# A change to a kernel

A Trainium2 kernel in raw Bass. Each change is traced through the code before it is run; then its result is given, and at the end why.

## The inputs

From the reference program:

~~~python
D_MODEL = 1024
BATCH = 1
SEQ = 512
DEPTH = 2
DEC_BATCH = 8
DEC_SEQ = 8
PAST_LEN = 4096
PAGE_SIZE = 128
POOL_WINDOWS = (2, 4, 8, 16)
POOL_GROUPS = 4
POOL_GW = D_MODEL // 16
POOL_W = POOL_GROUPS * POOL_GW
POOL_KEEP = max(POOL_WINDOWS) - 1
MLA_HEADS = 8
QK_NOPE = D_MODEL // 16
QK_ROPE = D_MODEL // 32
V_HEAD = D_MODEL // 16
Q_LORA = 3 * D_MODEL // 8
KV_LORA = D_MODEL // 4
ROPE_THETA = 10000.0
MLA_SCALE = (QK_NOPE + QK_ROPE) ** -0.5
Q_BLOCK = 128
GM_CHUNK = 128
GM_GROUPS = 4
GM_GC = D_MODEL // 16
GM_W = GM_GROUPS * GM_GC
D_FF = ((8 * D_MODEL // 3 + 255) // 256) * 256
CONV_W = 3
N_GATES = 3
IN_SIZES = (POOL_W, Q_LORA, KV_LORA, QK_ROPE, GM_W, GM_W, N_GATES * D_MODEL)
IN_COLS = sum(IN_SIZES)
IN_SPLITS = tuple(int(v) for v in np.cumsum(IN_SIZES)[:-1])
ALPHA = (2.0 * DEPTH) ** 0.25
BETA = (8.0 * DEPTH) ** -0.25
RMS_EPS = 1e-6
LN_EPS = 1e-5
kernel_name = "hybrid_pool_mla_gmlp_deepnorm_step"
~~~

The reference program's inputs, by name, type and shape:

~~~text
x_prompt: float32 [1, 512, 1024]
x_sample: float32 [8, 8, 1024]
cache_ckv: float32 [2, 320, 128, 256]
cache_kpe: float32 [2, 320, 128, 32]
state_pool: float32 [2, 8, 15, 256]
state_ffn: float32 [2, 8, 2, 5632]
page_table: int32 [8, 32]
w_in: float32 [2, 1024, 4512]
pool_w: float32 [2, 4, 64, 64]
pool_scale: float32 [2, 256]
w_pool_out: float32 [2, 256, 1024]
q_norm_g: float32 [2, 384]
w_uq: float32 [2, 384, 768]
kv_norm_g: float32 [2, 256]
w_uk: float32 [2, 256, 8, 64]
w_uv: float32 [2, 256, 8, 64]
w_mla_out: float32 [2, 512, 1024]
v_norm_g: float32 [2, 256]
v_norm_b: float32 [2, 256]
w_spatial: float32 [2, 4, 128, 128]
b_spatial: float32 [2, 4, 128]
w_gmlp_out: float32 [2, 256, 1024]
w_out: float32 [2, 1024, 1024]
ln1_g: float32 [2, 1024]
ln1_b: float32 [2, 1024]
w_up: float32 [2, 1024, 5632]
conv_w: float32 [2, 3, 5632]
conv_b: float32 [2, 5632]
w_down: float32 [2, 2816, 1024]
ln2_g: float32 [2, 1024]
ln2_b: float32 [2, 1024]
~~~

## The kernel

This version passes the check below. Parts that the changes do not touch are left out, as marked.

~~~python
from contextlib import ExitStack
import concourse.bass as bass
from concourse import mybir
F32 = mybir.dt.float32
F32R = mybir.dt.float32r
I32 = mybir.dt.int32
ALU = mybir.AluOpType
ACT = mybir.ActivationFunctionType
AX = mybir.AxisListType
P = 128
D = 1024
DT = D // P
SEQ = 512
DB, DS = 8, 8
NS = DB * DS
T = SEQ + NS
HT = T // 2
DEPTH = 2
PAGES = 32
WINDOWS = (2, 4, 8, 16)
KEEP = max(WINDOWS) - 1
HEADS, NOPE, ROPE, VH = 8, 64, 32, 64
QL, KL = 384, 256
QT, KT = QL // P, KL // P
FF = 2816
FT = FF // P
FH = FT // 2
SCALE = float((NOPE + ROPE) ** -0.5)
ALPHA = float((2.0 * DEPTH) ** 0.25)
RMS_EPS, LN_EPS = 1e-6, 1e-5
NEG = -1.0e30
KR0 = 256 + QL + KL
UV0 = KR0 + ROPE
GATE0 = UV0 + 512
EXTP = KEEP + SEQ
EXTS = KEEP + DS
# ... lines 37 to 49 stand in the diff
UW = FH * P
WSTEP = 128
IN_FIRST = (0, 1, 2, 3, 4, 10)
UP_FIRST = (0, 2, 4)
U_INA, U_IN, U_UQ, U_MIX, U_OUT, U_UPA = 0, 6, 18, 20, 52, 68
# ... lines 55 to 78 left out
BRANCH_W = B_BD + 4 * NS
N_MEET = 2
CONST_COLS = [("ident", 128), ("rot", 128), ("cos", T), ("sin", T), ("triu", 128), ("cmask", 128),
              ("two_i", 64), ("bmask", 64), ("ones", 128), ("sel", 512), ("swap", 128),
              ("ramp", 32), ("invw", 2), ("maskn", 256), ("pmod", 1)]
# ... lines 84 to 90 stand in the diff
        top = [0]
        def region(nbytes):
            base = top[0]
            top[0] += (nbytes + 31) // 32 * 32
            return base
        r_x = region(DT * TB)
        r_xs = region(2 * DT * TB)
        r_m = region(2 * FH * TB)
        r_y = region(4 * TB)
        r_z = region(11 * TB)
        r_q = region(18432)
# ... lines 102 to 108 stand in the diff
            return nc.alloc_sbuf_tensor_at("m_" + name, shape, dt, offset=base + offset, align_bytes=4)
        X = at("X", [P, DT, T], F32, r_x)
        XH = at("XH", [P, DT, T], F32R, r_xs)
        XL = at("XL", [P, DT, T], F32R, r_xs + DT * TB)
        LSQ = at("LSQ", [P, DT, T], F32, r_xs + DT * TB)
        Z = at("Z", [P, 10, T], F32, r_z)
        CQH = at("CQH", [P, QT, T], F32R, r_xs)
        CQL = at("CQL", [P, QT, T], F32R, r_xs + 3 * TB)
        QR = at("QR", [P, 2, T], F32, r_xs + 6 * TB)
        ROT = at("ROT", [P, 3, T], F32, r_xs + 8 * TB)
# ... lines 119 to 124 left out
        CKS = at("CKS", [P, KT, NS], F32, o); o += KT * NS * 4
        VN = at("VN", [NS, KL], F32, o); o += KL * 4
        CKH = at("CKH", [P, KT, T], F32R, o); o += KT * TB
        CKL = at("CKL", [P, KT, T], F32R, o); o += KT * TB
        assert o <= r_m + 17 * TB
        OAC = at("OAC", [P, DB, KL], F32, r_m + 17 * TB)
# ... lines 131 to 141 left out
        assert o <= r_m + 2 * FH * TB
        SQV = at("SQV", [P, 2, T], F32, o); o += 2 * TB
        assert o <= r_m + 2 * FH * TB
        DD = at("DD", [P, 2, T], F32, r_t)
        YA = at("YA", [P, 2, T], F32, r_y)
        YC = at("YC", [P, 2, T], F32, r_y + 2 * TB)
        YL = at("YL", [P, 4, T], F32R, r_y)
        OLS = at("OLS", [P, KT, 512], F32, r_q)
        WUKT = at("WUKT", [P, 4, KL], F32, r_q + 4096)
# ... lines 151 to 161 stand in the diff
        PRB = at("PRB", [P, 512], F32, r_t)
        o = r_t + 2048
        NMX = at("NMX", [P, DB, 5], F32, o); o += DB * 5 * 4
        SU = at("SU", [P, DB, 4], F32, o); o += DB * 16
        AL = at("AL", [P, DB, 4], F32, o); o += DB * 16
# ... lines 167 to 173 left out
        o = r_xs
# ... lines 175 to 177 left out
        WUKH = at("WUKH", [P, KT, 512], F32R, r_xs)
        WUKL = at("WUKL", [P, KT, 512], F32R, r_xs + 4096)
        WUVH = at("WUVH", [P, KT, 512], F32R, r_xs + 8192)
        WUVL = at("WUVL", [P, KT, 512], F32R, r_xs + 12288)
        assert o <= r_xs + 2 * DT * TB
        KNH = at("KNH", [P, 4, SEQ], F32R, r_z)
        KNL = at("KNL", [P, 4, SEQ], F32R, r_z + 8192)
        WUK2 = at("WUK2", [P, KT, 512], F32, r_q + 4096)
# ... lines 186 to 188 left out
        YBH = at("YBH", [P, 4, T], F32R, r_z)
        YBL = at("YBL", [P, 4, T], F32R, r_z + 4 * TB)
        SIG = at("SIG", [P, 3, T], F32, r_z + 8 * TB)
# ... lines 192 to 199 left out
        SFT = at("SFT", [P, 2 * FT, 16], F32, r_z + 22528)
        o = r_z
# ... lines 202 to 206 left out
        assert o <= r_z + 22528
# ... lines 208 to 210 left out
        WS = [at(f"WS{n}", [P, UW if n in (0, 1, 5, 6) else D], F32, o) for n, o in
              enumerate((r_w, r_w + UW * 4, r_m + 16 * TB, r_m + 16 * TB + D * 4, r_t, r_q + 3 * TB, r_q + 3 * TB + UW * 4))]
        WH = [at(f"WH{n}", [P, D if n in (2, 3) else UW], F32R, o) for n, o in
              enumerate((r_w + 2 * UW * 4, r_w + 3 * UW * 4, r_y, r_q + 8192, r_z, r_z + 2 * UW * 4))]
        WL = [at(f"WL{n}", [P, D if n in (2, 3) else UW], F32R, o) for n, o in
              enumerate((r_w + 4 * UW * 4, r_w + 5 * UW * 4, r_y + D * 4, r_q + 8192 + D * 4,
                         r_z + UW * 4, r_z + 3 * UW * 4))]
        CST = at("CST", [P, CONST_W], F32, r_c)
        PARS = at("PARS", [P, DEPTH * NPAR], F32, r_p)
        IDXS = at("IDXS", [P, 2, DB * NG], I32, r_i)
        PTB = at("PTB", [P, DB * PAGES], I32, r_z + 3 * TB)
        PTF = at("PTF", [P, 2, DB * NG], F32, r_z + 3 * TB + 1024)
# ... lines 223 to 227 left out
        col, C = 0, {}
        for name, n in CONST_COLS:
            C[name] = CST[:, col:col + n]
# ... lines 231 to 233 left out
        PS = ctx.enter_context(nc.psum_tensor("PS", [P, 8, 512], F32))
# ... lines 235 to 240 left out
        S = {}
        for names in (
# ... lines 243 to 253 left out
                "g_landed0 g_landed1 g_landed2 g_landed3 qs_turned",
                "in_mm in_max in_exp in_turned in_pt in_pv in_set even_mm kt_mm kt_act kt_dve s_mm s_max s_exp p_turned "
# ... lines 256 to 259 left out
                "sf_in e_prefix0 e_prefix1 e_free0 e_free1 c_ready silu h_ready h_hi h_lo",
        ):
            for name in names.split():
                S[name] = ctx.enter_context(nc.semaphore("s_" + name))
        def past(e):
# ... lines 265 to 270 stand in the diff
            e.drain().then_inc(S[mine], 1)
            for other in ("met_pe", "met_act", "met_dve"):
                e.wait_ge(S[other], l * N_MEET + k + 1)
            past(e)
        def half_of(half):
            return slice(half * HT, (half + 1) * HT)
        def param(l, c):
            return PARS[:, l * NPAR + c:l * NPAR + c + 1]
        def ln(n, half, k=DT):
# ... lines 280 to 284 left out
        def pair(par, rows=slice(0, P)):
            return PS[rows, 2 * par:2 * par + 2, 0:HT]
# ... lines 287 to 294 left out
        def _(sp):
# ... lines 296 to 311 left out
            for c in range(4):
                k = slice(2 * c, 2 * c + 2)
                sp.dma_start(X[:, k, 0:HT], x_t[:, k, 0:HT]).then_inc(S[f"x_in{c}"], 16)
            for l in range(DEPTH):
# ... lines 316 to 329 left out
                sp.wait_ge(S["pv_mm"], CREDIT["pv_mm"] + (l + 1) * NU2)
# ... lines 331 to 353 left out
        def _(pool):
            for name, n in CREDIT.items():
                pool.sem_inc(S[name], n)
            def norm(l, n, m0):
                def sum_up(half, k):
# ... lines 359 to 363 left out
                    pool.tensor_tensor(XS[:, h], X[:, 0, h] if k == 1 else XS[:, h], X[:, k, h], ALU.add)
# ... lines 365 to 367 left out
                def sum_squares(half, k):
                    pool.wait_ge(S["n_sq"], ln(n, half, k + 1))
                    h = half_of(half)
                    pool.tensor_tensor(SS[:, h], LSQ[:, 0, h] if k == 1 else SS[:, h], LSQ[:, k, h], ALU.add)
# ... lines 372 to 374 left out
                def add_bias(half, k):
                    pool.wait_ge(S["n_lo"], ln(n + 1, half, k + 1))
                    h = half_of(half)
                    pool.tensor_scalar(X[:, k, h], X[:, k, h], param(l, (C_1B, C_2B)[n % 2] + k), None, ALU.add)\
# ... lines 379 to 392 left out
            for l in range(DEPTH):
                pool.wait_ge(S["yc"], l + 1)
                past(pool)
                for u in range(NU2):
                    b, j = u // 4, u % 4
                    if u == 1:
                        for other in ("met_pe", "met_act", "met_dve"):
                            pool.wait_ge(S[other], l * N_MEET + 1)
                    if u == 3:
                        pool.wait_ge(S["s_mm"], l * NU2 + 1)
# ... lines 403 to 416 stand in the diff
        @block.scalar
        def _(act):
            def copy(out, in_):
                return nc.scalar.activation(out, in_, ACT.Copy)
# ... lines 421 to 431 left out
            act.dma_start(PTB[:, :], page_table.rearrange("b n -> (b n)").partition_broadcast(P))\
# ... lines 433 to 506 left out
            for l in range(DEPTH):
# ... lines 508 to 598 left out
                act.dma_start(o_kpe[bass.ds(l, 1)].rearrange("o r t -> (o r) t"), Z[0:ROPE, 5, :])\
# ... lines 600 to 610 left out
                copy(CKH[:, :, :], Z[:, 3:5, :]).then_inc(S["ck_hi"], 1)
                act.wait_ge(S["vn_mm"], l + 1)
                copy(VN[:, :], PS[0:NS, 1, 0:256])
                act.wait_ge(S["qs_mm"], l + 1)
                for ct in range(KT):
# ... lines 616 to 624 stand in the diff
                for t in range(4):
                    nc.scalar.activation(PRB[:, t * NS:(t + 1) * NS], PS[:, 7, t * NS:(t + 1) * NS], ACT.Exp,
                                         bias=MXI[:, t:t + 1], scale=-1.0,
                                         accum_out=SUI[:, t:t + 1]).then_inc(S["in_exp"], 1)
                act.wait_ge(S["in_turned"], l + 1)
                copy(PT[0:NS, :, :], PS[0:NS, 6, :].rearrange("p (t q) -> p t q", t=4)).then_inc(S["in_pt"], 1)
                def keys(u):
                    for half in range(2):
                        act.wait_ge(S["kt_mm"], l * NU2 + u + 2 * half + 1)
                        copy(KT2[:, half, 0, :], PS[:, 2 + 2 * half, :]).then_inc(S["kt_act"], 1)
                def probs(u):
                    act.wait_ge(S["p_turned"], l * NU2 + u + 1)
                    act.wait_ge(S["pv_mm"], CREDIT["pv_mm"] + l * NU2 + u)
                    if u == 0:
                        act.wait_ge(S["in_pv"], l + 1)
                    copy(PT[:, :, :], PS[:, 6, :].rearrange("p (j q) -> p j q", j=4)).then_inc(S["pt_ev"], 1)
# ... lines 641 to 650 stand in the diff
                for u in range(NU2):
                    if u % 4 == 0:
                        keys(u)
                    if u >= 1:
                        probs(u - 1)
                    exponentials(u)
                    if u == NU2 - 2:
                        act.wait_ge(S["wuk2_in"], (l + 1) * 16)
                        act.wait_ge(S["pv_mm"], CREDIT["pv_mm"] + l * NU2 + NU2 - 2)
                        copy(WUKH[:, :, :], WUK2[:, :, :]).then_inc(S["pre_hi"], 1)
                    if u == NU2 - 1:
# ... lines 662 to 670 left out
                probs(NU2 - 1)
# ... lines 672 to 674 left out
                copy(IDR[:, :], C["ident"])
                for z in (0, 2):
                    nc.scalar.activation(CM3[:, z * P:(z + 1) * P], C["ident"], ACT.Copy, scale=0.0)
                copy(CM3[:, P:2 * P], C["cmask"]).then_inc(S["pre_hi"], 1)
# ... lines 679 to 681 left out
                nc.scalar.activation(CEX[:, :, :], CDF[:, :, :], ACT.Exp).then_inc(S["cex"], 1)
# ... lines 683 to 687 left out
                def exponentials(u):
                    n = (u % 4 + 1) * P
                    act.wait_ge(S["a_max"], l * 16 + u + 1)
                    for e in range(2):
                        slot = 2 * (u % 2) + e
                        act.wait_ge(S["a_turned"], CREDIT["a_turned"] + l * 32 + 2 * u + e - 3)
                        nc.scalar.activation(PP[:, slot, 0:n], PS[:, slot, 0:n], ACT.Exp,
# ... lines 695 to 793 left out
        def _(pe):
# ... lines 795 to 871 left out
            ident = C["ident"]
            for l in range(DEPTH):
# ... lines 874 to 933 left out
                def turn_rope(u):
# ... lines 935 to 939 left out
                    for h in range(2):
                        mm = pe.matmul(PS[:, 6 + h, 0:HT], C["rot"], QR[:, u, h * HT:(h + 1) * HT], start=True, stop=True)
# ... lines 942 to 956 left out
                for i in range(4):
                    for ct in range(KT):
                        for e in range(2):
                            half = slice(64 * e, 64 * e + 64)
                            at0 = (ct * 4 + i) * NS
                            mm = pe.matmul(PS[:, 4 + e, at0:at0 + NS], WUKT[half, i, ct * P:(ct + 1) * P], QS[half, i, :],
# ... lines 963 to 966 left out
                for ct in range(KT):
                    mm = pe.transpose(PS[0:NS, 1, ct * P:(ct + 1) * P], Z[:, 3 + ct, SEQ:T], ident)
                mm.then_inc(S["vn_mm"], 1)
                for u in range(2):
                    pe.wait_ge(S["qpe"], l * 2 + u + 1)
                    for r in range(4):
                        h = 4 * u + r
                        mm = pe.matmul(PS[:, 0, h * NS:(h + 1) * NS], C["sel"][:, r * P:(r + 1) * P], QPE[:, u, SEQ:T],
# ... lines 975 to 977 left out
                for t in range(4):
                    out, q = PS[:, 7, t * NS:(t + 1) * NS], slice(t * P, (t + 1) * P)
                    for ct in range(KT):
                        pe.matmul(out, QSF[:, ct, q], CKS[:, ct, :], start=(ct == 0), stop=False)
                    mm = pe.matmul(out, QSP[0:ROPE, q], KPF[0:ROPE, SEQ:T], start=False, stop=True)
# ... lines 983 to 1033 stand in the diff
                    pe.wait_ge(S["kt_dve"], (l * NU2 + u) // 2 + 2)
                    nope_scores(u, 1).then_inc(S["s_mm"], 1)
# ... lines 1036 to 1057 stand in the diff
                    mm = pe.matmul(PS[:, 7 - t // 2, t % 2 * KL:(t % 2 + 1) * KL], PT[0:NS, t, :], VN[:, :], start=True, stop=True)
                mm.then_inc(S["in_pv"], 1)
# ... lines 1060 to 1085 stand in the diff
                        c = slice(i * P, (i + 1) * P)
                        mm = three(PS[:, i, :], WUKH[:, ct, c], WUKL[:, ct, c],
                                   CKH[:, ct, 0:SEQ], CKL[:, ct, 0:SEQ], ct == 0, ct == KT - 1)
                    mm.then_inc(S["kn_mm"], 1)
                def prompt_values(kt, bank):
                    for ct in range(KT):
                        c = slice(kt * P, (kt + 1) * P)
                        mm = three(PS[:, bank, :], CKH[:, ct, c], CKL[:, ct, c],
                                   WUVH[:, ct, :], WUVL[:, ct, :], ct == 0, ct == KT - 1)
# ... lines 1095 to 1098 left out
                pe.wait_ge(S["s_exp"], (l + 1) * NU2)
                turn_probs(NU2 - 1)
                prompt_keys(2)
                prompt_keys(3)
                values(NU2 - 1)
                pe.wait_ge(S["pre_lo"], 2 * l + 2)
                prompt_values(0, 6)
                pe.wait_ge(S["o_acc"], CREDIT["o_acc"] + (l + 1) * NU2)
                prompt_values(1, 7)
                pe.wait_ge(S["cmb"], l + 1)
                pe.matmul(PS[:, 4, 0:2 * DB], C["swap"], CMB[:, :, :].rearrange("p a b -> p (a b)"), start=True, stop=True)\
# ... lines 1110 to 1115 left out
                for ct in range(KT):
                    for b in range(DB):
                        mm = pe.matmul(PS[:, 2 + ct, b * NS:(b + 1) * NS], OAC[:, b, ct * P:(ct + 1) * P], DG[:, b, :],
# ... lines 1119 to 1122 left out
                def sample_values():
                    pe.wait_ge(S["ols"], l * 2 + 2)
                    for h in range(HEADS):
                        c = slice(h * NS, (h + 1) * NS)
                        for ct in range(KT):
                            mm = pe.matmul(PS[0:NS, 7, c], OLS[:, ct, c], WUV[:, ct, c], start=(ct == 0), stop=(ct == KT - 1))
                    mm.then_inc(S["v_mm"], 1)
                def scores(u):
                    i, qt = u // 4, u % 4
                    n, q = max(2, qt + 1) * P, slice(qt * P, (qt + 1) * P)
                    pe.wait_ge(S["a_exp"], CREDIT["a_exp"] + l * 32 + 2 * u - 2)
                    out = [PS[:, 2 * (u % 2) + e, :] for e in range(2)]
                    nope = [slice(64 * e, 64 * e + 64) for e in range(2)]
# ... lines 1136 to 1142 left out
                    at0 = max(0, qt - 1) * P
# ... lines 1144 to 1149 left out
                def turn_probs(u):
                    for e in range(2):
                        h = 2 * u + e
                        pe.wait_ge(S["a_exp"], CREDIT["a_exp"] + l * 32 + h + 1)
                        if h >= 3:
                            bank_of = h - 3
                            pe.wait_ge(S[f"a_pt{bank_of % 2}"], l * 16 + bank_of // 2 + 1)
                        for k in range(u % 4 + 1):
                            mm = pe.transpose(PS[:, 4 + h % 3, k * P:(k + 1) * P],
                                              PP[:, 2 * (u % 2) + e, k * P:(k + 1) * P], ident)
                        mm.then_inc(S["a_turned"], 1)
                def values(u):
                    i, qt = u // 4, u % 4
                    pe.wait_ge(S["a_yb"], CREDIT["a_yb"] + l * 16 + u)
                    for e in range(2):
                        pe.wait_ge(S[f"a_pt{e}"], l * 16 + u + 1)
                        for k in range(qt + 1):
                            at0 = qt * P + e * VH
# ... lines 1168 to 1224 left out
        def _(dve):
# ... lines 1226 to 1234 left out
            def centre(n, half, ks):
                h = half_of(half)
                for k in ks:
                    dve.wait_ge(S["n_sum"], 2 * n + half + 1)
                    dve.scalar_tensor_tensor(out=X[:, k, h], in0=PS[:, 4 + half, 0:HT], scalar=-1.0 / D,
                                             in1=X[:, k, h], op0=ALU.mult, op1=ALU.add).then_inc(S["n_xc"], 1)
# ... lines 1241 to 1248 left out
            def scaled(n, half, k):
# ... lines 1250 to 1252 left out
                dve.scalar_tensor_tensor(out=X[:, k, h], in0=X[:, k, h], scalar=param(n // 2, (C_1G, C_2G)[n % 2] + k),
                                         in1=RN[:, h], op0=ALU.mult, op1=ALU.mult).then_inc(S["n_xn"], 1)
            def normal_lo(n, half, k):
# ... lines 1256 to 1262 left out
                dve.scalar_tensor_tensor(out=XL[:, k, h], in0=X[:, k, h], scalar=param(n // 2, (C_1B, C_2B)[n % 2] + k),
                                         in1=XH[:, k, h].bitcast(F32), op0=ALU.add, op1=ALU.subtract).then_inc(S["n_lo"], 1)
            def half_passes(l, n, u0, m0, width, residual):
                for u in range(16):
# ... lines 1267 to 1269 left out
                    dve.scalar_tensor_tensor(out=x, in0=x, scalar=residual, in1=PS[:, 2 * par + half, 0:HT],
                                             op0=ALU.mult, op1=ALU.add).then_inc(S[f"mm_free{par}"], 1)
# ... lines 1272 to 1326 left out
                if k in (1, 3, 7):
                    weight_lo(U_INA + (0, 1, 2)[(k + 1) // 4])
            weight_lo(U_INA + 3)
            def page_rows():
# ... lines 1331 to 1343 stand in the diff
            for l in range(DEPTH):
                first_halves(l, 2 * l - 1, U_INA, U_IN)
                def branch_set_up():
                    if l == 0:
# ... lines 1348 to 1353 left out
                    dve.tensor_tensor(WST[:, :, :], WSN, C["triu"].rearrange("p (o t) -> p o t", o=1).to_broadcast([P, 4, P]),
                                      ALU.mult)
                    dve.tensor_tensor(BDW[:, :, :], BDI, C["bmask"][0:NS, :].rearrange("p (o c) -> p o c", o=1)
                                      .to_broadcast([NS, 4, NS]), ALU.mult).then_inc(S["mask"], 1)
# ... lines 1358 to 1363 left out
                def mean_square(k, bank, n, eps, sem):
                    dve.tensor_scalar(h2(RS[:, k, :]), pair(bank), 1.0 / n, eps, ALU.mult, ALU.add).then_inc(S[sem], 1)
# ... lines 1366 to 1368 left out
                def deviation(i):
                    for e, src in ((0, T1), (1, T2)):
                        half = slice(64 * e, 64 * e + 64)
                        inv = C["invw"][half, i:i + 1]
                        dve.scalar_tensor_tensor(out=DD[half, i, 0:SEQ], in0=src[half, i, KEEP:EXTP], scalar=inv,
                                                 in1=EX[half, i, KEEP:EXTP], op0=ALU.mult, op1=ALU.subtract)
                        ins = dve.scalar_tensor_tensor(
# ... lines 1376 to 1378 left out
                            op0=ALU.mult, op1=ALU.subtract)
                    ins.then_inc(S["dd"], 1)
                for m in range(11):
# ... lines 1382 to 1385 left out
                    if m == 2:
                        dve.wait_ge(S["v_sum"], l + 1)
                        for i in range(2):
                            ins = dve.scalar_tensor_tensor(out=h2(Z[:, 8 + i, :]), in0=pair(2), scalar=-1.0 / 256,
                                                           in1=h2(Z[:, 8 + i, :]), op0=ALU.mult, op1=ALU.add)
# ... lines 1391 to 1409 left out
                    if m == 7:
                        for k in range(QT):
                            dve.scalar_tensor_tensor(out=Z[:, k, :], in0=Z[:, k, :], scalar=param(l, C_QG + k),
                                                     in1=RS[:, 0, :], op0=ALU.mult, op1=ALU.mult).then_inc(S["q_lat"], 1)
# ... lines 1414 to 1462 left out
                def rope_query(u):
                    dve.wait_ge(S["rq_mm"], l * 2 + u + 1)
                    dve.tensor_tensor(h2(ROT[:, u, :]), pair(3), h2(C["sin"]), ALU.mult).then_inc(S["rq_ev"], 1)
                    dve.tensor_tensor(QPE[:, u, :], QR[:, u, :], C["cos"], ALU.mult)
                    dve.drain()
                    dve.tensor_tensor(QPE[:, u, :], QPE[:, u, :], ROT[:, u, :], ALU.add).then_inc(S["qpe"], 1)
                query_lo(0, 0)
                dve.wait_ge(S["kr_rot"], l + 1)
                dve.tensor_tensor(h2(ROT[:, 2, :]), pair(2), h2(C["sin"]), ALU.mult).then_inc(S["rot_read"], 1)
                dve.tensor_tensor(Z[:, 5, :], Z[:, 5, :], C["cos"], ALU.mult)
                dve.drain()
                dve.tensor_tensor(Z[:, 5, :], Z[:, 5, :], ROT[:, 2, :], ALU.add).then_inc(S["kpe"], 1)
                query_lo(1, 1)
                dve.wait_ge(S["z_ev"], (l + 1) * 16)
                dve.tensor_tensor(YC[:, :, :], YC[:, :, :], Z[:, 6:8, :], ALU.mult).then_inc(S["yc"], 1)
# ... lines 1478 to 1482 left out
                for ct in range(KT):
                    dst = QSF[:, ct, :].rearrange("p (b i e t) -> p i e b t", b=DB, i=4, e=2)[:, :, 1, :, :]
                    dve.tensor_copy(dst, PS[:, 5, ct * 256:(ct + 1) * 256].rearrange("p (i b t) -> p i b t", i=4, b=DB))
# ... lines 1486 to 1488 left out
                dve.tensor_copy(QSP[:, :].rearrange("p (b h t) -> p h b t", b=DB, h=HEADS),
# ... lines 1490 to 1495 left out
                dve.tensor_tensor(PS[:, 7, 0:4 * NS], PS[:, 7, 0:4 * NS], C["maskn"], ALU.add)
                dve.drain()
                for t in range(4):
                    out = PS[:, 7, t * NS:(t + 1) * NS]
                    dve.tensor_scalar(out, out, -SCALE, None, ALU.mult, ALU.min,
# ... lines 1501 to 1506 left out
                def keys(u):
                    for half in range(2):
                        dve.wait_ge(S["kt_mm"], l * NU2 + u + 2 * half + 2)
                        dve.tensor_copy(KT2[:, half, 1, :], PS[:, 3 + 2 * half, :]).then_inc(S["kt_dve"], 1)
# ... lines 1511 to 1517 stand in the diff
                    b, j = u // 4, u % 4
                    dve.wait_ge(S["s_exp"], l * NU2 + u + 1)
                    dve.wait_ge(S["pv_mm"], CREDIT["pv_mm"] + l * NU2 + u + 1)
                    dve.wait_ge(S["o_acc"], CREDIT["o_acc"] + l * NU2 + u)
                    al = AL[:, b, j:j + 1]
                    dve.scalar_tensor_tensor(out=LR[:, b:b + 1], in0=LR[:, b:b + 1], scalar=al, in1=SU[:, b, j:j + 1],
                                             op0=ALU.mult, op1=ALU.add)
                    dve.scalar_tensor_tensor(out=OAC[:, b, :], in0=OAC[:, b, :], scalar=al, in1=PS[:, 7, 0:KL],
                                             op0=ALU.mult, op1=ALU.add).then_inc(S["o_acc"], 1)
                keys(0)
# ... lines 1528 to 1537 left out
                for u in range(1, NU2):
                    if u % 4 == 0:
                        keys(u)
                    maximum(u)
                    accumulate(u - 1)
                    if u == NU2 - 2:
                        dve.wait_ge(S["pre_hi"], 3 * l + 1)
                        lo(WUKL[:, :, :], WUK2[:, :, :], WUKH[:, :, :]).then_inc(S["pre_lo"], 1)
                    if u == NU2 - 1:
# ... lines 1547 to 1551 left out
                accumulate(NU2 - 1)
# ... lines 1553 to 1597 left out
                def weighted(u):
# ... lines 1599 to 1603 left out
                    dve.tensor_tensor(YBT[:, qt, i * P:(i + 1) * P].rearrange("p (e v) -> p e v", e=2),
                                      PS[:, 7, qt * P:(qt + 1) * P].rearrange("p (e v) -> p e v", e=2),
                                      SUM[:, 1, u, :].rearrange("p (e o) -> p e o", o=1).to_broadcast([P, 2, VH]),
                                      ALU.mult).then_inc(S["a_yb"], 1)
# ... lines 1608 to 1624 left out
                with dve.Fori(0, DT) as i:
# ... lines 1626 to 1645 left out
                    dve.tensor_tensor(MX[:, :], MX[:, :], MT[:, :], ALU.add).then_inc(S["m_sum"], 1)
# ... lines 1647 to 1655 left out
                def up_tile(hf, j, width, halved=False, last=False):
                    n0 = (l * 2 + hf) * FH + j
                    u0 = l * NU + U_FFN[hf] + 2 * j
                    for par in range(2):
# ... lines 1660 to 1678 left out
                        dve.scalar_tensor_tensor(out=cc, in0=e[:, 0:CV - 2], scalar=tap(0), in1=cc,
                                                 op0=ALU.mult, op1=ALU.add).then_inc(S[f"e_free{par}"], 1)
# ... lines 1681 to 1698 left out
                for hf in range(2):
# ... lines 1700 to 1707 left out
                    up_tile(hf, FH - 1, UW, last=hf == 1)
                    if hf == 0:
                        dve.wait_ge(S["n_x"], ln(2 * l, 1))
                        for m in range(DT):
# ... lines 1712 to 1714 left out
                            dve.scalar_tensor_tensor(out=h2(x), in0=h2(x), scalar=ALPHA, in1=pair(par),
                                                     op0=ALU.mult, op1=ALU.add).then_inc(S[f"mm_free{par}"], 1)
                            weight_lo(l * NU + U_DOWN[0] + m + 2, UW if m < DT - 2 else D)
                        dve.drain()
                    else:
                        for u in (2, 3):
                            weight_lo(l * NU + U_DOWN[1] + u, UW)
                        half_passes(l, 2 * l + 1, U_DOWN[1], M_DOWN[1], UW, 1.0)
# ... lines 1723 to 1728 left out
def _constants():
    import numpy as np
    c = {name: np.zeros((P, n), np.float32) for name, n in CONST_COLS}
    p, t = np.arange(P), np.arange(T)
    c["ident"][:] = np.eye(P)
    c["ones"][:] = 1.0
    for d in range(P):
        if d % ROPE < ROPE // 2:
            c["rot"][d + ROPE // 2, d] = -1.0
        else:
            c["rot"][d - ROPE // 2, d] = 1.0
    pos = np.where(t < SEQ, t, PAGES * 128 + (t - SEQ) % DS).astype(np.float32)
    half = ROPE // 2
    inv = np.float32(10000.0) ** (-np.arange(half, dtype=np.float32) / np.float32(half))
    ang = (pos[None, :] * inv[p % half][:, None]).astype(np.float32).astype(np.float64)
    c["cos"][:], c["sin"][:] = np.cos(ang), np.sin(ang)
    c["triu"][:] = p[:, None] <= p[None, :]
    c["cmask"][:] = np.where(p[None, :] <= p[:, None], 0.0, NEG)
    s = np.arange(NS)
# ... lines 1748 to 1751 left out
    for i in range(2):
        w = np.where(p < 64, WINDOWS[2 * i], WINDOWS[2 * i + 1])[:, None]
        c["ramp"][:, 16 * i:16 * i + 16] = w / np.minimum(np.arange(16)[None, :] + 1, w)
        c["invw"][:, i:i + 1] = 1.0 / w
    c["swap"][:] = p[:, None] == (p[None, :] + 64) % P
# ... lines 1757 to 1763 stand in the diff
    out = np.zeros((DEPTH, NW, P, UW), np.float32)
    def put(l, u, *blocks):
        blocks = [b.reshape(-1, P, b.shape[1]).transpose(1, 0, 2) for b in blocks]
        flat = np.concatenate(blocks, axis=1).reshape(P, -1)
        out[l, u, :, 0:flat.shape[1]] = flat
    for l in range(DEPTH):
        w_in = w["w_in"][l]
        starts = [UV0 + 256, UV0 + 384, 256, 384, 512, 0, P, 256 + QL, 256 + QL + P, None, UV0, UV0 + P]
        for m, c0 in enumerate(starts):
            put(l, W_IN + m, np.tile(w_in[:, KR0:KR0 + ROPE], (1, 4)) if c0 is None else w_in[:, c0:c0 + P])
        heads = w["w_uq"][l].reshape(QL, HEADS, NOPE + ROPE)
        for u in range(2):
            four = heads[:, 4 * u:4 * u + 4]
            put(l, W_UQ + u, np.concatenate([four[:, :, 0:NOPE].reshape(QL, 256),
                                             four[:, :, NOPE:].reshape(QL, 128)], axis=1))
        for i in range(DT):
            c = slice(i * P, (i + 1) * P)
# ... lines 1781 to 1792 left out
    return out.reshape(DEPTH * NW, P, UW)
def _per_feature(a):
    import numpy as np
    return np.ascontiguousarray(a.reshape(a.shape[0], -1, P).transpose(2, 1, 0))
def _branch_inputs(w):
    import numpy as np
    out = np.zeros((DEPTH, P, BRANCH_W), np.float32)
    for l in range(DEPTH):
        out[l, :, B_SP:B_WS] = _per_feature(w["state_pool"][l].reshape(DB * KEEP, 256)).reshape(P, -1)
        out[l, :, B_WS:B_PW] = w["w_spatial"][l].transpose(2, 0, 1).reshape(P, -1)
        for g in range(4):
            half, i = slice(64 * (g % 2), 64 * (g % 2) + 64), g // 2
# ... lines 1805 to 1807 left out
            out[l, 0:NS, B_BD + g * NS:B_BD + (g + 1) * NS] = np.tile(w["w_spatial"][l, g, 0:DS, 0:DS].T, (DB, DB))
    return out
def _parameters(w):
    import numpy as np
    out = np.zeros((P, DEPTH, NPAR), np.float32)
    for l in range(DEPTH):
        rows = [w[n][l] for n in ("pool_scale", "q_norm_g", "kv_norm_g", "v_norm_g", "v_norm_b",
                                  "ln1_g", "ln1_b", "ln2_g", "ln2_b", "conv_w", "conv_b")]
        out[:, l, :] = np.concatenate([r.reshape(-1, P) for r in rows], axis=0).T
    return out
def _outputs(r):
    import numpy as np
    y = r["y"].transpose(2, 1, 0).reshape(T, D)
    ckv = r["ckv"].transpose(0, 3, 2, 1).reshape(DEPTH, T, KL)
    kpe = r["kpe"].transpose(0, 2, 1)
    pool_p = r["pool_p"].transpose(0, 3, 2, 1).reshape(DEPTH, 1, KEEP, 256)
    pool_s = r["pool_s"].transpose(0, 3, 2, 1).reshape(DEPTH, DB, KEEP, 256)
    tail = r["tail"].reshape(DEPTH, 2, P, 2, FH, 18).transpose(0, 5, 3, 1, 4, 2).reshape(DEPTH, 18, 2 * FF)
    return tuple(np.ascontiguousarray(a) for a in (
        y[None, 0:SEQ], y[SEQ:].reshape(DB, DS, D),
        ckv[:, 0:SEQ].reshape(DEPTH, 4, P, KL), kpe[:, 0:SEQ].reshape(DEPTH, 4, P, ROPE),
        ckv[:, SEQ:].reshape(DEPTH, DB, DS, KL), kpe[:, SEQ:].reshape(DEPTH, DB, DS, ROPE),
        pool_p, pool_s, tail[:, None, 0:2], tail[:, 2:].reshape(DEPTH, DB, 2, 2 * FF), r["gv"]))
_INS = ["x_t", "cache_rows", "cache_wide", "page_table", "branch_in", "w_uk", "w_ukt", "w_uv", "state_ffn_t",
        "params", "w_units", "consts"]
_OUTS = {"y": (P, DT, T), "ckv": (DEPTH, P, KT, T), "kpe": (DEPTH, ROPE, T), "pool_p": (DEPTH, P, 2, KEEP),
         "pool_s": (DEPTH, P, 2, DB * KEEP), "tail": (DEPTH, 2, P, 2 * FH, 18), "gv": (DEPTH, DB, DS, 256)}
def kernel(**inputs):
    import numpy as np
    import concourse.bacc as bacc
# ... lines 1838 to 1846 stand in the diff
            "w_ukt": w["w_uk"].reshape(DEPTH, KL, 4, P).transpose(0, 3, 2, 1),
            "state_ffn_t": np.stack([_per_feature(w["state_ffn"][l].reshape(2 * DB, 2 * FF)) for l in range(DEPTH)]),
            "params": _parameters(w), "w_units": _weight_units(w), "consts": _constants()}
    arrays, args = {}, []
    for name in _INS:
        a = np.ascontiguousarray(laid[name] if name in laid else w[name])
        arrays[f"in_{name}"] = a
        args.append(nc.dram_tensor(f"in_{name}", a.shape, mybir.dt.from_np(a.dtype), kind="ExternalInput").ap())
    for name, shape in _OUTS.items():
        args.append(nc.dram_tensor(f"out_{name}", shape, F32, kind="ExternalOutput").ap())
    build(nc, *args)
    r = run_bass_kernel_spmd(nc, [arrays], core_ids=[0])
    return _outputs({name: np.asarray(r.results[0][f"out_{name}"]) for name in _OUTS})
~~~

## The check

Each version is built for the chip and then run in the instruction-level simulator with its race detector on. The run must end, and the outputs must be finite and agree with the reference within bounds. A version can fail by a data race, a semaphore race, a deadlock, NaN or inf, wrong values, a read of memory that it has not written, or a refusal by the build. The simulator fills memory that was never written with NaN and refuses most reads of bytes that still belong to an earlier tile.

## Change 1, to the kernel above

~~~diff
--- before.py
+++ after.py
@@ -37,13 +37,15 @@
 EXT = EXTP + DB * EXTS
 CVP, CVS = 2 + SEQ, 2 + DS
 CV = CVP + DB * CVS
-GP = 4
+GP = 2
 NG = PAGES // GP
-NU2 = DB * NG // 2
+NQ = 4
+NU2 = DB * NG // NQ
 NF = 3
-ROW = 4 * KL + P
+HP = P // 2
+ROW = 2 * KL + HP
 KEYS_AT = ROW
-FROW = ROW + 8 * P
+FROW = ROW + 4 * P
 W_IN, W_UQ, W_MIX, W_OUT, W_FFN = 0, 12, 14, 46, 54
 W_HALF = 2 * FH + DT
 NW = W_FFN + 2 * W_HALF
@@ -84,7 +86,7 @@
 CONST_W = sum(n for _, n in CONST_COLS)
 def build(nc, x_t, cache_rows, cache_wide, page_table, branch_in, w_uk, w_ukt, w_uv, state_ffn_t, params,
           w_units, consts, o_y, o_ckv, o_kpe, o_pool_p, o_pool_s, o_tail, o_gv):
-    n_pool = cache_rows.shape[1] // 32
+    n_pool = cache_rows.shape[1] // HP
     ctx = ExitStack()
     with ctx:
         TB = T * 4
@@ -102,7 +104,7 @@
         r_w = region(6 * UW * 4)
         r_c = region(CONST_W * 4)
         r_p = region(2 * NPAR * 4)
-        r_i = region(2 * 64 * 4)
+        r_i = region(2 * DB * NG * 4)
         r_t = region(4608)
         base = (nc.sbuf_base + 31) // 32 * 32
         def at(name, shape, dt, offset):
@@ -151,11 +153,11 @@
         WUV = at("WUV", [P, KT, 512], F32, r_q + 8192)
         QSF = at("QSF", [P, KT, 512], F32, r_q + 12288)
         QSP = at("QSP", [P, 512], F32, r_q + 16384)
-        RAWT = at("RAWT", [P, 2, ROW], F32, r_z + 6 * TB)
-        RAWF = [at(f"RAWF{n}", [P, 2, FROW], F32, o) for n, o in enumerate((r_xs, r_xs + 2 * FROW * 4, r_w))]
-        assert 4 * FROW * 4 <= 2 * DT * TB
-        QSR = [at(f"QSR{c}", [P, KT, 512], F32, r_w + 2 * FROW * 4 + (c - 1) * 4096) for c in range(1, 4)]
-        assert 2 * FROW * 4 + 3 * 4096 <= 6 * UW * 4
+        RAWT = at("RAWT", [P, NQ, ROW], F32, r_z + 6 * TB)
+        RAWF = [at(f"RAWF{n}", [P, NQ, FROW], F32, o) for n, o in enumerate((r_xs, r_xs + NQ * FROW * 4, r_w))]
+        assert 2 * NQ * FROW * 4 <= 2 * DT * TB
+        QSR = at("QSR", [P, KT, 512], F32, r_w + NQ * FROW * 4)
+        assert NQ * FROW * 4 + 4096 <= 6 * UW * 4
         KT2 = at("KT2", [P, 2, KT, 512], F32, r_z)
         PT = at("PT", [P, 4, P], F32, r_z + 8192)
         DG = at("DG", [P, DB, NS], F32, r_t)
@@ -265,6 +267,10 @@
             e.sem_inc(S["past"], 1)
         def raw_of(u):
             return RAWF[u % 4 - 1] if u % 4 else RAWT
+        def score_bank(u):
+            return (0, 2, 0, 4)[u % 4]
+        def score_banks(u):
+            return PS[:, score_bank(u):score_bank(u) + 2, 0:256]
         def landings(l, u):
             return (l * NU2 + u) // 4 + 1
         def meet(e, mine, l, k):
@@ -403,14 +409,14 @@
                     pool.wait_ge(S["pv_mm"], CREDIT["pv_mm"] + l * NU2 + u - 3)
                     past(pool)
                     source = cache_wide if u % 4 else cache_rows
-                    for half in range(2):
-                        g = b * NG + half * 4 + j
+                    for q in range(NQ):
+                        g = b * NG + NQ * j + q
                         pool.indirect_dma_start(
-                            raw_of(u)[:, half, :], None, source.rearrange("l n c -> (l n) c"),
+                            raw_of(u)[:, q, :], None, source.rearrange("l n c -> (l n) c"),
                             bass.IndirectOffsetOnAxis(ap=IDXS[:, l, g:g + 1], axis=0))\
                             .then_inc(S[f"g_landed{u % 4}"], 16)
                 for n in range(4):
-                    pool.wait_ge(S[f"g_landed{n}"], 32 * landings(l, NU2 - 4 + n))
+                    pool.wait_ge(S[f"g_landed{n}"], 16 * NQ * landings(l, NU2 - 4 + n))
                 past(pool)
                 norm(l, 2 * l, M_OUT)
                 norm(l, 2 * l + 1, M_DOWN[1])
@@ -616,9 +622,9 @@
                     dst = QSF[:, ct, :].rearrange("p (b i e t) -> p i e b t", b=DB, i=4, e=2)[:, :, 0, :, :]
                     copy(dst, PS[:, 4, ct * 256:(ct + 1) * 256].rearrange("p (i b t) -> p i b t", i=4, b=DB))
                 meet(act, "met_act", l, 0)
-                for c in range(1, 4):
-                    for to, at0, n in ((0, 32 * c, P - 32 * c), (P - 32 * c, 0, 32 * c)):
-                        act.dma_start(QSR[c - 1][to:to + n, :, :], QSF[at0:at0 + n, :, :]).then_inc(S["qs_turned"], 16)
+                for e in range(2):
+                    act.dma_start(QSR[64 * e:64 * e + 64, :, :], QSF[64 - 64 * e:128 - 64 * e, :, :])\
+                        .then_inc(S["qs_turned"], 16)
                 act.dma_start(WUK2[:, :, :], w_uk[bass.ds(l, 1)].rearrange("o (k p) h n -> p (o k) (h n)", p=P))\
                     .then_inc(S["wuk2_in"], 16)
                 act.wait_ge(S["in_max"], l * 4 + 4)
@@ -641,10 +647,9 @@
                 def exponentials(u):
                     b, j = u // 4, u % 4
                     act.wait_ge(S["s_max"], l * NU2 + u + 1)
-                    banks = 4 if u % 4 else 2
-                    s0 = PS[:, 2:6, 0:P] if u % 4 else PS[:, 0:2, 0:256]
-                    nc.scalar.activation(PRB[:, :].rearrange("p (j k x) -> p k j x", j=4, k=banks),
-                                         s0.rearrange("p k (j x) -> p k j x", j=4), ACT.Exp,
+                    s0 = score_banks(u)
+                    nc.scalar.activation(PRB[:, :].rearrange("p (a k x) -> p k a x", a=4, k=2),
+                                         s0.rearrange("p k (a x) -> p k a x", a=4), ACT.Exp,
                                          bias=NMX[:, b, j + 1:j + 2], scale=-1.0, accum_out=SU[:, b, j:j + 1])
                     nc.scalar.activation(AL[:, b, j:j + 1], NMX[:, b, j:j + 1], ACT.Exp,
                                          bias=NMX[:, b, j + 1:j + 2], scale=-1.0).then_inc(S["s_exp"], 1)
@@ -983,51 +988,47 @@
                 mm.then_inc(S["in_mm"], 1)
                 def turn_keys(u, half):
                     for ct in range(KT):
-                        for j in range(4):
-                            c = j * KL + ct * P
-                            mm = pe.transpose(PS[:, 2 + 2 * half + ct, j * P:(j + 1) * P],
-                                              raw_of(u)[:, half, c:c + P], ident)
+                        for c in range(2):
+                            for j in range(2):
+                                at0 = j * KL + ct * P
+                                mm = pe.transpose(PS[:, 2 + 2 * half + ct, (2 * c + j) * P:(2 * c + j + 1) * P],
+                                                  raw_of(u)[:, 2 * half + c, at0:at0 + P], ident)
                         mm.then_inc(S["kt_mm"], 1)
-                def rope_scores(u, pages):
-                    if pages[0] == 1:
-                        pe.wait_ge(S["even_mm"], (l * NU2 + u) // 4 + 1)
-                    q = slice(u // 4 * 64, (u // 4 + 1) * 64)
-                    for s in pages:
-                        rows = slice(32 * s, 32 * s + 32)
-                        for half in range(2):
-                            out = PS[64 * half:64 * half + 64, s // 2, 0:256].rearrange("p (j s m) -> p j s m", j=4, s=2)
-                            mm = pe.matmul(out[:, :, s % 2, :], QSP[rows, q],
-                                           raw_of(u)[rows, half, 4 * KL:ROW].rearrange("p (j m) -> p j m", j=4),
-                                           start=(s % 2 == 0), stop=False)
-                    if pages[0] == 0:
-                        mm.then_inc(S["even_mm"], 1)
+                def rope_scores(u, j, start=False, stop=False):
+                    rows_of = slice(u // 4 * 64, (u // 4 + 1) * 64)
+                    for half in range(2):
+                        for c in range(2):
+                            for h in range(2):
+                                rows = slice(64 * h + 32 * j, 64 * h + 32 * j + 32)
+                                at0 = half * P + j * HP
+                                mm = pe.matmul(PS[64 * c:64 * c + 64, score_bank(u) + h, at0:at0 + HP], QSP[rows, rows_of],
+                                               raw_of(u)[rows, 2 * half + c, 2 * KL:ROW],
+                                               start=(start and half == 0), stop=(stop and half == 1))
+                    return mm
                 def nope_scores(u, ct):
-                    q = slice(u // 4 * 64, (u // 4 + 1) * 64)
-                    for k in range(2):
-                        for half in range(2):
-                            keys = KT2[:, half, ct, :].rearrange("p (j s m) -> p j s m", j=4, s=4)
-                            mm = pe.matmul(PS[64 * half:64 * half + 64, k, 0:256], QSF[:, ct, q], keys[:, :, 2 * k:2 * k + 2, :],
-                                           start=False, stop=(ct == KT - 1))
+                    rows_of = slice(u // 4 * 64, (u // 4 + 1) * 64)
+                    keys = KT2[:, :, ct, :].rearrange("p q (c j h m) -> p q c j h m", c=2, j=2, h=2)
+                    for h in range(2):
+                        for c in range(2):
+                            mm = pe.matmul(PS[64 * c:64 * c + 64, score_bank(u) + h, 0:256], QSF[:, ct, rows_of],
+                                           keys[:, :, c, :, h, :], start=False, stop=(ct == KT - 1))
                     return mm
                 def turn_probs(u):
                     for j in range(4):
                         mm = pe.transpose(PS[:, 6, j * P:(j + 1) * P], PRB[:, j * P:(j + 1) * P], ident)
                     mm.then_inc(S["p_turned"], 1)
                 def scores_by_feature(u, groups):
-                    q = slice(u // 4 * 64, (u // 4 + 1) * 64)
+                    rows_of = slice(u // 4 * 64, (u // 4 + 1) * 64)
                     for g in groups:
-                        for s in range(4):
-                            rows = slice(32 * s, 32 * s + 32)
-                            if g < 8:
-                                ct, c = g // 4, (g - s) % 4
-                                weights = QSF[rows, ct, q] if c == 0 else QSR[c - 1][rows, ct, q]
-                                at0 = KEYS_AT + g * P
-                            else:
-                                weights, at0 = QSP[rows, q], 4 * KL
-                            for half in range(2):
-                                mm = pe.matmul(PS[64 * half:64 * half + 64, 2 + s, 0:P], weights,
-                                               raw_of(u)[rows, half, at0:at0 + P], start=(g == 0), stop=(g == 8))
-                    return mm
+                        for half in range(2):
+                            for c in range(2):
+                                for h in range(2):
+                                    rows = slice(64 * h, 64 * h + 64)
+                                    weights = (QSF if g % 2 == h else QSR)[rows, g // 2, rows_of]
+                                    at0 = KEYS_AT + g * P
+                                    pe.matmul(PS[64 * c:64 * c + 64, score_bank(u) + h, half * P:(half + 1) * P], weights,
+                                              raw_of(u)[rows, 2 * half + c, at0:at0 + P],
+                                              start=(g == 0 and half == 0), stop=False)
                 def scores(u):
                     pe.wait_ge(S["kt_act"], (l * NU2 + u) // 2 + 2)
                     nope_scores(u, 0)
@@ -1036,22 +1037,24 @@
                 def values(u):
                     pe.wait_ge(S["pt_ev"], l * NU2 + u + 1)
                     pe.wait_ge(S["o_acc"], CREDIT["o_acc"] + l * NU2 + u)
-                    for j in range(4):
-                        for half in range(2):
-                            mm = pe.matmul(PS[64 * half:64 * half + 64, 7, 0:KL], PT[:, j, 64 * half:64 * half + 64],
-                                           raw_of(u)[:, half, j * KL:(j + 1) * KL], start=(j == 0), stop=(j == 3))
+                    for a in range(4):
+                        for c in range(2):
+                            j = a % 2
+                            mm = pe.matmul(PS[64 * c:64 * c + 64, 7, 0:KL], PT[:, a, 64 * c:64 * c + 64],
+                                           raw_of(u)[:, 2 * (a // 2) + c, j * KL:(j + 1) * KL], start=(a == 0), stop=(a == 3))
                     mm.then_inc(S["pv_mm"], 1)
                 def landed(u):
-                    pe.wait_ge(S[f"g_landed{u % 4}"], 32 * landings(l, u))
+                    pe.wait_ge(S[f"g_landed{u % 4}"], 16 * NQ * landings(l, u))
                 landed(0)
                 turn_keys(0, 0)
-                rope_scores(0, (0, 2))
+                rope_scores(0, 0, start=True).then_inc(S["even_mm"], 1)
                 turn_keys(0, 1)
                 pe.wait_ge(S["in_exp"], (l + 1) * 4)
                 for t in range(4):
                     mm = pe.transpose(PS[0:NS, 6, t * P:(t + 1) * P], PRB[:, t * NS:(t + 1) * NS], ident)
                 mm.then_inc(S["in_turned"], 1)
-                rope_scores(0, (1, 3))
+                pe.wait_ge(S["even_mm"], l * NU2 // 4 + 1)
+                rope_scores(0, 1)
                 scores(0)
                 pe.wait_ge(S["in_pt"], l + 1)
                 for t in range(4):
@@ -1060,26 +1063,26 @@
                 for u in range(1, NU2):
                     landed(u)
                     if u % 4 == 0:
-                        rope_scores(u, (0, 2))
+                        rope_scores(u, 0, start=True).then_inc(S["even_mm"], 1)
+                        turn_keys(u, 0)
                         pe.wait_ge(S["s_exp"], l * NU2 + u)
-                        turn_keys(u, 0)
                         turn_probs(u - 1)
                         turn_keys(u, 1)
-                        rope_scores(u, (1, 3))
+                        pe.wait_ge(S["even_mm"], (l * NU2 + u) // 4 + 1)
+                        rope_scores(u, 1)
                         scores(u)
-                    elif u % 4 == 1:
+                    else:
                         if u == 1:
-                            pe.wait_ge(S["qs_turned"], (l + 1) * 96)
-                        scores_by_feature(u, range(0, 5))
+                            pe.wait_ge(S["qs_turned"], (l + 1) * 32)
+                        scores_by_feature(u, (0,))
+                        rope_scores(u, 0)
+                        scores_by_feature(u, (1,))
                         pe.wait_ge(S["s_exp"], l * NU2 + u)
                         if u == 1:
                             pe.wait_ge(S["in_set"], l + 1)
                         turn_probs(u - 1)
-                        scores_by_feature(u, range(5, 9)).then_inc(S["s_mm"], 1)
-                    else:
-                        pe.wait_ge(S["s_exp"], l * NU2 + u)
-                        turn_probs(u - 1)
-                        scores_by_feature(u, range(0, 9)).then_inc(S["s_mm"], 1)
+                        scores_by_feature(u, (2, 3))
+                        rope_scores(u, 1, stop=True).then_inc(S["s_mm"], 1)
                     values(u - 1)
                 def prompt_keys(i):
                     for ct in range(KT):
@@ -1331,13 +1334,13 @@
                 dve.wait_ge(S["table"], 16)
                 dve.wait_ge(S["consts"], 16)
                 for r in range(GP):
-                    quad = slice(32 * r, 32 * r + 32)
-                    dve.tensor_copy(PTF[quad, 0, :], PTB[quad, :].rearrange("p (n r) -> p n r", r=GP)[:, :, r])
+                    rows = slice(HP * r, HP * r + HP)
+                    dve.tensor_copy(PTF[rows, 0, :], PTB[rows, :].rearrange("p (n r) -> p n r", r=GP)[:, :, r])
                 dve.drain()
                 for ll in range(1, -1, -1):
-                    dve.tensor_scalar(PTF[:, ll, :], PTF[:, 0, :], 32.0, C["pmod"], ALU.mult, ALU.add)
+                    dve.tensor_scalar(PTF[:, ll, :], PTF[:, 0, :], float(HP), C["pmod"], ALU.mult, ALU.add)
                     dve.drain()
-                dve.tensor_scalar(PTF[:, 1, :], PTF[:, 1, :], float(n_pool * 32), None, ALU.add)
+                dve.tensor_scalar(PTF[:, 1, :], PTF[:, 1, :], float(n_pool * HP), None, ALU.add)
                 dve.drain()
                 dve.tensor_copy(IDXS[:, :, :], PTF[:, :, :])
                 dve.wait_ge(S["params"], 16)
@@ -1511,7 +1514,7 @@
                 def maximum(u):
                     b, j = u // 4, u % 4
                     dve.wait_ge(S["s_mm"], l * NU2 + u + 1)
-                    s0 = PS[:, 2:6, 0:P] if u % 4 else PS[:, 0:2, 0:256]
+                    s0 = score_banks(u)
                     dve.tensor_scalar(s0, s0, -SCALE, NMX[:, b, j:j + 1], ALU.mult, ALU.min,
                                       accum_out=NMX[:, b, j + 1:j + 2]).then_inc(S["s_max"], 1)
                 def accumulate(u):
@@ -1757,7 +1760,7 @@
     b = 2 * np.arange(4)[None, :, None] + p[:, None, None] // 64
     allowed = (s[None, None, :] // DS == b) & (s[None, None, :] % DS <= (p % DS)[:, None, None])
     c["maskn"][:] = np.where(allowed, 0.0, NEG).reshape(P, 4 * NS)
-    c["pmod"][:, 0] = p % 32
+    c["pmod"][:, 0] = p % HP
     return np.concatenate([c[name] for name, _ in CONST_COLS], axis=1)
 def _weight_units(w):
     import numpy as np
@@ -1838,9 +1841,9 @@
     from concourse.bass_utils import run_bass_kernel_spmd
     nc = bacc.Bacc("TRN2", target_bir_lowering=False, num_devices=1)
     w = {k: np.asarray(v) for k, v in inputs.items()}
-    rows = np.concatenate([w["cache_ckv"].reshape(DEPTH, -1, 32, 4 * KL), w["cache_kpe"].reshape(DEPTH, -1, 32, 4, ROPE)
-                           .transpose(0, 1, 4, 3, 2).reshape(DEPTH, -1, ROPE, P)], axis=3)
-    by_feature = w["cache_ckv"].reshape(DEPTH, -1, 32, 4, 8, 32).transpose(0, 1, 5, 4, 3, 2).reshape(DEPTH, -1, 32, 8 * P)
+    rows = np.concatenate([w["cache_ckv"].reshape(DEPTH, -1, HP, 2 * KL),
+                           w["cache_kpe"].reshape(DEPTH, -1, HP, 2, ROPE).transpose(0, 1, 3, 4, 2).reshape(DEPTH, -1, HP, HP)], axis=3)
+    by_feature = w["cache_ckv"].reshape(DEPTH, -1, HP, 2, 4, 64).transpose(0, 1, 5, 4, 3, 2).reshape(DEPTH, -1, HP, 4 * P)
     wide = np.concatenate([rows, by_feature], axis=3)
     x = np.concatenate([w["x_prompt"].reshape(SEQ, D), w["x_sample"].reshape(NS, D)], axis=0)
     laid = {"x_t": _per_feature(x), "cache_rows": rows.reshape(DEPTH, -1, ROW), "cache_wide": wide.reshape(DEPTH, -1, FROW), "branch_in": _branch_inputs(w),
~~~

### Trace

1. Hunks in order.
- Constants: `GP` 4→2, so NG=16; NQ=4, NU2=8·16/4=32 (unchanged); HP=64; ROW=576; FROW=1088.
- `n_pool` divides by HP; `r_i` grows to 1024 bytes.
- `RAWT`, `RAWF` become [P,4,·]; `QSR` becomes one [P,KT,512] tensor.
- New `score_bank`: banks (0,1), (2,3), (0,1), (4,5) for u%4=0..3.
- Pool: four gathers per unit, waits of 64 per landing.
- ACT: two `QSR` DMAs; `exponentials` reads `score_banks`.
- PE: `turn_keys`, `rope_scores`, `nope_scores`, `scores_by_feature`, `values` and unit order rewritten.
- DVE: index arithmetic and `maximum`. Constants: `pmod`. Host: `rows`, `by_feature`.

2. Space. TB=2304 and UW·4=5632. Regions: 18432+36864+50688+9216+25344+18432+33792=192768. CONST_W is 2851 columns, giving 11424 padded. The parameter rows count 219 (2+3+2+2+2+32+132+44), giving 1760 padded. With 1024 and 4608 the total is 211584 bytes. Usable is about 208 KiB, 212992, leaving 1408 before `nc.sbuf_base`, which is not printed. The earlier total was 512 less, so only a base in a narrow window would refuse this one. Inside regions: `RAWF` is 4·1088·4=17408 bytes, as before. 2·17408=34816 ≤ 36864, and 17408+4096=21504 ≤ 33792. `PTF` ends at 3·TB+2048, still inside Z row 3 (TB=2304).

3. Page indices. For r=0,1, rows 64r..64r+63 receive page entry 2n+r. The index is page·64 + p%64, plus n_pool·64 for layer 1. `cache_rows` has pages·64 rows, so n_pool is the page count. `g = b*16 + 4*j + q` runs to 7·16+15=127, inside DB·NG=128. Every float is a small integer. In range.

4. Semaphore counts on landing. Each unit gives 4·16=64 to `g_landed{u%4}`. For u=0, l=0 the wait is 64·1; u=5 waits 64·2; l=1, u=31 waits 64·16. Only a full set of four satisfies each value, since the next set into the same semaphore is issued after `pv_mm` shows `values(u-4)` done, which PE issues after its own landing wait. The reused buffer is protected by the same wait.

5. Host layout. `rows` row m holds tokens 2m and 2m+1; the kpe part puts row 32j+r, column m. `by_feature` has row f, column g·128+j·64+m. On a gathered tile partition 64h+f belongs to page h. In `rope_scores`, `rows = 64h+32j` matches kpe and writes columns `half*P + j*HP`. In `scores_by_feature`, group g writes columns half·128+(j,m). In `nope_scores`, the transposed column is (2c+j)·128+64h+m and the slice `keys[:, :, c, :, h, :]` gives half, j, m. All three place a token alike: bank h, column 128half+64j+m, rows 64c.

6. Is `QSR` the right swap? QSR[0:64]=QSF[64:128] and the reverse. Group g needs feature partition 64(g%2)+f at rows 64h: `QSF` if g%2==h, otherwise `QSR`, with ct=g//2. Correct for g=0..3. `QSF` is half written by DVE, but `meet(act,"met_act",l,0)` waits on `met_dve` before the DMAs. PE waits `(l+1)*32`, equal to two DMAs of 16 per layer.

7. Probabilities. `PRB[a*128+k*64+x]` takes bank k, column 64a+x, so a=2half+j and the row after transposition is 64h+m. `values` multiplies PT[:,a,64c..] by tile 2(a//2)+c, columns from (a%2)·KL. That is the same token set for row block c.

8. Written bits. At u%4==0, `rope_scores(u,0,start=True)` starts only at half 0. Per bank and per c, that clears the 2 KiB bank over two quadrants. half 1 then overwrites clear columns, rope j=1 overwrites columns 64..127 and 192..255, and `nope_scores` adds on all 256. In a feature unit g=0, half=0 clears; half 1 overwrites 128..255; everything after adds. No start recurs within a unit, so nothing is lost. In a feature unit `stop` is set only at half 1 of the last rope, but the Trainium skill's PSUM page says `last_mm` has no observable effect on hardware.

9. Bank reuse without a wait at the head of a unit. u=1 writes 2,3 first: `scores(0)` waited `kt_act`≥2 and `kt_dve`≥2, so both copies had left those banks. u=2 writes 0,1: step 1 waited `s_exp`≥1, so unit 0 is read. u=3 writes 4,5, freed by the same key copies. u=4: rope writes 0,1, and step 3 waited `s_exp`≥3, covering unit 2. `turn_keys(4,0)`, now before the wait, writes 2,3, last read by unit 1, also covered. `turn_keys(4,1)` writes 4,5, read by unit 3; the line `pe.wait_ge(S["s_exp"], l*NU2+u)` precedes it with value 4. Concurrent ACT and DVE work on scores is always on another pair.

10. Row tiles in one bank. Different row tiles may not write one bank × quadrant together. Bank h receives only rows from half h of the array: K=64 at 64h, rope at 64h and at 64h+32. Can rope j=0 (rows 64h..+31) overlap rope j=1 (rows 64h+32..)? At u%4==0 `even_mm` separates them: incremented on the last j=0 matmul, waited at l·8+u/4+1. In feature units no semaphore stands between. There `scores_by_feature(u,(1,))` and `(2,3)` come in between, using all 64 rows and therefore sharing array rows with both. The tensor engine page says matmuls start and complete in program order; sharing rows removes the concurrency that disjoint tiles have. Adjacent pairs (K=64 then j=0, j=0 then K=64, K=64 then j=1) all share rows in their bank. Whether the detector accepts an order carried through an intermediate tile is not shown; this stays the main doubt.

11. Deadlock around u=4. ACT runs exponentials(3), then `keys(4)` awaiting `kt_mm` 5..8 across both engines. In unit 4 PE needs from ACT only `s_exp`=4 to reach `turn_keys(4,1)`; it does not need probs(3) first. DVE `keys(4)` follows accumulate(2). PE `scores(4)` then waits `kt_act`≥4, met. Bank 6 for `turn_probs(3)` is free because `values(2)` waited `pt_ev`. No cycle.

12. Operand rules. K=64, M=64 tiles start at 0 or 64; rope tiles at 0/32/64/96. Output widths 64, 128, 256 stay inside one bank. The moving keys have three free dimensions. At the tail u=31 uses 4,5, and `s_exp`≥(l+1)·32 precedes prompt_keys(2). Lines 1095–1098 are omitted; banks 0,1 are already read out by step 31's wait.

13. Nothing certain was found. The riskiest access is rope j=1 writing the bank rope j=0 wrote from another row tile, closed by `scores_by_feature(u, (2, 3))` between them. A row-tile PSUM conflict is the likeliest failure if one exists. The forecast is a pass.

Verdict before the run: it passes the check (chance of passing: 71 in 100).

### Result

The version failed with a data race.

~~~text
PsumBankConflict: PSUM bank conflict (core 0): PE WRITE(PS) and the earlier PE WRITE(PS) both use PSUM bank 2, partitions 0-31, and nothing orders them: the earlier instruction is PE instruction #841 and engine PE is only synchronized with PE instructions through #828. PSUM collision: two Tensor Engine matmuls from different row tiles (stationary operands at SBUF partitions 0 and 32, tiling mode 32x64) write the same PSUM bank quadrant (partitions 0-63 and 0-63) without ordering. The PE array runs different row tiles of one tiling mode concurrently; on trn2 this is NRT error 1004 (PSUM_COLLISION) at 4 or more fp32 columns per matmul and silently wrong sums at 1-2 columns.
Prior Instruction I-5521 :  PE Matmult out=[dt.float32@PS_set+1152:[[4096, 64], [1, 64]]] in=[dt.float32@m_RAWF0_88_set+2688:[[4352, 32], [1, 64]], dt.float32@m_QSP_86_set:[[512, 32], [1, 64]]] start_tensor_calc=False stop_tensor_calc=False tile_size=(32, 64) tile_position=(0, 0) 
Current Instruction I-5555 :  PE Matmult out=[dt.float32@PS_set+1088:[[4096, 64], [1, 64]]] in=[dt.float32@m_RAWF0_88_set+139776:[[4352, 32], [1, 64]], dt.float32@m_QSP_86_set+16384:[[512, 32], [1, 64]]] start_tensor_calc=False stop_tensor_calc=False tile_size=(32, 64) tile_position=(32, 0) 
~~~

## Trying a fix

Steps 10 and 13 of the trace located it: #841 is `rope_scores(1, 0)` at row tile 0, and the current write is `rope_scores(1, 1)` at row tile 32, both in bank 2. PE is synchronized only through #828; intervening `scores_by_feature` is no completion wait. Feature units need their own `even_mm` increment and wait.

~~~diff
--- before.py
+++ after.py
@@ -1054,5 +1054,5 @@
                     mm = pe.transpose(PS[0:NS, 6, t * P:(t + 1) * P], PRB[:, t * NS:(t + 1) * NS], ident)
                 mm.then_inc(S["in_turned"], 1)
-                pe.wait_ge(S["even_mm"], l * NU2 // 4 + 1)
+                pe.wait_ge(S["even_mm"], l * NU2 + 1)
                 rope_scores(0, 1)
                 scores(0)
@@ -1069,5 +1069,5 @@
                         turn_probs(u - 1)
                         turn_keys(u, 1)
-                        pe.wait_ge(S["even_mm"], (l * NU2 + u) // 4 + 1)
+                        pe.wait_ge(S["even_mm"], l * NU2 + u + 1)
                         rope_scores(u, 1)
                         scores(u)
@@ -1076,5 +1076,5 @@
                             pe.wait_ge(S["qs_turned"], (l + 1) * 32)
                         scores_by_feature(u, (0,))
-                        rope_scores(u, 0)
+                        rope_scores(u, 0).then_inc(S["even_mm"], 1)
                         scores_by_feature(u, (1,))
                         pe.wait_ge(S["s_exp"], l * NU2 + u)
@@ -1083,4 +1083,5 @@
                         turn_probs(u - 1)
                         scores_by_feature(u, (2, 3))
+                        pe.wait_ge(S["even_mm"], l * NU2 + u + 1)
                         rope_scores(u, 1, stop=True).then_inc(S["s_mm"], 1)
                     values(u - 1)
~~~

Every unit now increments `even_mm` once after its j=0 tiles and waits for l*NU2+u+1 before j=1, the pattern that unit 0 already used without a report. Each increment is issued by PE before its own wait, so no cycle arises, and the count ends at 64. Space is unchanged. The remaining risks are a hidden value or race fault in later units, or an `even_mm` use in left-out lines; a pass is expected. Chance of passing: 84 in 100.

The patched version passed the check.

The pass confirms that one completion wait per unit orders the two row tiles for the check. The patch cures the fault; it was not run on a chip. It gives up PE running on into j=1 before j=0 has finished in the feature units. At u%4==0 only the count changes, from one increment per four units to one per unit. The printed code shows no other place to mend.

## Why change 1 failed

The deciding rule is in the message, and the Trainium skill's PSUM page agrees: different row tiles may not access one bank at the same time, and software must synchronize them. Before change 1, feature units wrote `2 + s`, one bank per row tile, which protected them.

The chip is unclear (not run): the tensor engine page has matmuls start and complete in program order, and 64-row matmuls and transposes stand between.

The trace in hindsight. Step 10 went wrong. It found the very pair, stated "In feature units no semaphore stands between", and then closed it with "sharing rows removes the concurrency that disjoint tiles have". That is an inference: program order of matmuls was treated as the synchronization that the PSUM page asks software to provide. Step 13 repeated it as the closing line, `scores_by_feature(u, (2, 3))`. Step 10 also says too much in "Bank h receives only rows from half h of the array": at u%4==0 `nope_scores` runs 128-row matmuls into both banks of the pair. The failure did not turn on that.

The printed code showed the answer. The u%4==0 path, before and after change 1, waits on `even_mm` between row tiles that share a bank, although `turn_keys` and `turn_probs` already stand between there, so intervening full-array work was not relied on. The new code has its 32-row tiles in `rope_scores`, which puts both j of one h into the bank `score_bank(u) + h`.

The "step 31's wait" of step 12 is the `s_exp` wait of unit 31, in the wording that step 9 uses. The space sum in step 2 recounts correctly, and steps 4 to 9 hold.

To carry over. When a change folds matmuls from different 32-row tiles of one tiling mode into one PSUM bank and quadrant, check in every branch that, before the later tile's first matmul, PE has an explicit drain or waits for a semaphore increment ordered after the completion of the earlier tile's last one. The check does not take matmuls placed between as such a wait.
